# A change to a kernel

A Trainium2 kernel in Tile. Each change is traced through the code before it is run; then its result is given, and at the end why.

## The inputs

From the reference program:

~~~python
D_MODEL = 1024
BATCH = 1
SEQ = 1024
DEPTH = 2
HEAD_DIM = 64
SWA_HEADS = 6
SWA_KV_HEADS = 2
SWA_GROUP = SWA_HEADS // SWA_KV_HEADS
WINDOW = 128
POOL_WINDOWS = (2, 4, 8, 16)
POOL_GROUP_DIM = 64
POOL_DIM = POOL_GROUP_DIM * len(POOL_WINDOWS)
MLA_HEADS = 6
Q_LORA = 256
KV_LORA = 128
QK_NOPE = 64
QK_ROPE = 32
V_HEAD = 64
QK_HEAD = QK_NOPE + QK_ROPE
ROPE_THETA = 10000.0
Q_BLOCK = 128
N_BUCKETS = 32
MAX_DISTANCE = 128
SWA_Q_DIM = SWA_HEADS * HEAD_DIM
SWA_KV_DIM = SWA_KV_HEADS * HEAD_DIM
MLA_OUT_DIM = MLA_HEADS * V_HEAD
IN_SPLITS = (SWA_Q_DIM, SWA_KV_DIM, SWA_KV_DIM, POOL_DIM, Q_LORA, KV_LORA, QK_ROPE)
IN_DIM = sum(IN_SPLITS)
MIX_DIM = SWA_Q_DIM + POOL_DIM + MLA_OUT_DIM
D_FF = -(-8 * D_MODEL // (3 * 256)) * 256
EPS = 1e-6
kernel_name = "hybrid_swa_pool_mla_block"
_drawn_inputs = setup_inputs
def setup_inputs(seed: int = 0) -> dict:
    key = jax.random.key(seed)
    ks = iter(jax.random.split(key, 32))
    f32 = jnp.float32
    def dense(shape, fan_in):
        return jax.random.normal(next(ks), shape, f32) * fan_in ** -0.5
    def gain(shape):
        return 1.0 + 0.02 * jax.random.normal(next(ks), shape, f32)
    x = jax.random.normal(next(ks), (BATCH, SEQ, D_MODEL), f32)
    offsets = jax.random.randint(next(ks), (BATCH, 1), 0, 4096, dtype=jnp.int32)
    positions = offsets + jnp.arange(SEQ, dtype=jnp.int32)[None, :]
    return {
        "x": x,
        "positions": positions,
        "rel_bias": 0.5 * jax.random.normal(next(ks), (N_BUCKETS, SWA_HEADS), f32),
        "attn_norm": gain((DEPTH, D_MODEL)),
        "w_in": dense((DEPTH, D_MODEL, IN_DIM), D_MODEL),
        "swa_q_gain": gain((DEPTH, HEAD_DIM)),
        "swa_k_gain": gain((DEPTH, HEAD_DIM)),
        "swa_sinks": 0.5 * jax.random.normal(next(ks), (DEPTH, SWA_HEADS), f32),
        "pool_w": dense((DEPTH, len(POOL_WINDOWS), POOL_GROUP_DIM, POOL_GROUP_DIM), POOL_GROUP_DIM),
        "pool_scale": gain((DEPTH, POOL_DIM)),
        "mla_q_a_gain": gain((DEPTH, Q_LORA)),
        "mla_w_qb": dense((DEPTH, Q_LORA, MLA_HEADS * QK_HEAD), Q_LORA),
        "mla_kv_a_gain": gain((DEPTH, KV_LORA)),
        "mla_w_kvb": dense((DEPTH, KV_LORA, MLA_HEADS * (QK_NOPE + V_HEAD)), KV_LORA),
        "mla_q_nope_gain": gain((DEPTH, QK_NOPE)),
        "mla_q_rope_gain": gain((DEPTH, QK_ROPE)),
        "mla_k_nope_gain": gain((DEPTH, QK_NOPE)),
        "mla_k_rope_gain": gain((DEPTH, QK_ROPE)),
        "w_out": dense((DEPTH, MIX_DIM, D_MODEL), MIX_DIM),
        "ffn_norm": gain((DEPTH, D_MODEL)),
        "w_gate": dense((DEPTH, D_MODEL, D_FF), D_MODEL),
        "w_up": dense((DEPTH, D_MODEL, D_FF), D_MODEL),
        "w_down": dense((DEPTH, D_FF, D_MODEL), D_FF),
    }
def setup_inputs(seed=0):
    import zlib
    import numpy as np
    out = dict(_drawn_inputs(seed))
    spreads = {}
    factors = {'attn_norm': 4.373,
     'swa_q_gain': 8.0,
     'swa_k_gain': 8.0,
     'swa_sinks': 64.0,
     'pool_scale': 4.764,
     'mla_q_a_gain': 8.0,
     'mla_kv_a_gain': 8.0,
     'mla_q_nope_gain': 8.0,
     'mla_q_rope_gain': 8.0,
     'mla_k_nope_gain': 8.0,
     'mla_k_rope_gain': 8.0,
     'ffn_norm': 3.028}
    for name, (base, spread) in spreads.items():
        noise = np.random.default_rng([zlib.crc32(name.encode()), seed]).standard_normal(out[name].shape)
        drawn = base * np.exp(spread * noise) if base else spread * noise
        out[name] = __import__('jax').numpy.asarray(drawn.astype(out[name].dtype))
    for name, factor in factors.items():
        out[name] = (out[name] * factor).astype(out[name].dtype)
    return out
~~~

## The kernel

This version passes the check below. Parts that the changes do not touch are left out, as marked.

~~~python
import decimal
from contextlib import ExitStack, nullcontext
from itertools import chain
import numpy as np
import concourse.bass as bass
import concourse.tile as tile
from concourse import mybir
from concourse._compat import with_exitstack
F32 = mybir.dt.float32
F32R = mybir.dt.float32r
I32 = mybir.dt.int32
BF16 = mybir.dt.bfloat16
AF = mybir.ActivationFunctionType
ALU = mybir.AluOpType
AX = mybir.AxisListType
PSUM = bass.MemoryType.PSUM
DRAM = bass.MemoryType.DRAM
P = 128
S = 1024
D = 1024
NT = S // P
KT = D // P
IN = 1312
FF = 2816
NF = FF // P
DEPTH = 2
EPS = 1e-6
NEG = -1.0e30
TWO_PI = 6.283185307179586
@with_exitstack
def trunk(ctx: ExitStack, tc: tile.TileContext, A, out):
    nc = tc.nc
    ve, sc, gp, te, sy = nc.vector, nc.scalar, nc.gpsimd, nc.tensor, nc.sync
    def pool(stack, name, bufs=1, space=None, side=None):
        kw = {}
        if space is not None:
            kw["space"] = space
        if side is not None:
            kw["side"] = side
        if space != DRAM:
            kw["reuse_waits"] = "tile"
        return stack.enter_context(tc.tile_pool(name=name, bufs=bufs, **kw))
    def f(ap):
        return ap.bitcast(F32)
    def split(hi, lo, src):
        sc.copy(hi, src)
        ve.tensor_tensor(out=lo, in0=src, in1=f(hi), op=ALU.subtract)
    def mm3(dst, terms, first=True, last=True):
        n = len(terms)
        for i, (a, b) in enumerate(terms):
            te.matmul(dst, a, b, start=first and i == 0, stop=last and i == n - 1)
    def bcast(row, n):
        return row.unsqueeze(0).to_broadcast([P, n])
    cst = pool(ctx, "cst")
    dram = pool(ctx, "dram", space=DRAM)
    ident = cst.tile([P, P], F32, name="ident")
    nhalf = cst.tile([P, 32], F32, name="nhalf")
    gp.memset(nhalf, -0.5)
    cmask = cst.tile([P, P], F32R, name="cmask")
    identr = cst.tile([P, P], F32R, name="identr")
    invc = cst.tile([P, 2, 16], F32, name="invc")
    sinks = cst.tile([P, DEPTH, 6], F32, name="sinks")
    pscale = cst.tile([P, DEPTH, 2], F32, name="pscale")
    gq = cst.tile([P, DEPTH], F32, name="gq")
    gk = cst.tile([P, DEPTH], F32, name="gk")
    gm = cst.tile([P, DEPTH], F32, name="gm")
    gmk = cst.tile([P, DEPTH], F32, name="gmk")
    bias = cst.tile([P, 6, 256], F32, name="bias")
    cosT = cst.tile([P, NT, 16], F32, name="cosT")
    sinT = cst.tile([P, NT, 16], F32, name="sinT")
    krr = cst.tile([P, NT, 32], F32, name="krr")
    rc = cst.tile([P, NT, 2], F32, name="rc")
    rn = cst.tile([P, NT], F32, name="rn")
    xm = cst.tile([P, NT, KT, P], F32, name="xm")
# ... lines 75 to 78 left out
    xres = dram.tile([S, D], F32, name="xres")
    for l in range(DEPTH):
        xsrc = A["x"][0] if l == 0 else xres
        G = dict(
            ident=ident, xm=xm, xrow=xrow, krr=krr, rc=rc, cosT=cosT, sinT=sinT, bias=bias, sinks=sinks,
            pscale=pscale, invc=invc, nhalf=nhalf, gq=gq, gm=gm, cmask=cmask, identr=identr, rn=rn, xsrc=xsrc, dram=dram)
        phase1(nc, tc, A, l, pool, split, f, bcast, G, (gq, gk, gmk, dram) if l == 0 else None)
        phase2(nc, tc, A, l, pool, split, f, bcast, G)
        phase34(nc, tc, A, l, pool, split, f, bcast, G, xres, out)
def rstd_of(nc, ms, n, nhalf):
    nc.gpsimd.tensor_scalar(out=ms, in0=ms, scalar1=EPS, scalar2=None, op0=ALU.add)
    nc.gpsimd.tensor_tensor(out=ms, in0=ms, in1=nhalf[:, 0:n], op=ALU.pow)
    return ms
def rope(nc, pl, side, dst, src, tabs, t, heads, eng):
    C, Sn = tabs
    sh = [P, heads, 16]
    full = [P, heads, 32]
    a = pl.tile([P, 6, 32], F32, name="ropea", tag="ropea" + side)[:, 0:heads]
    b = pl.tile([P, 6, 32], F32, name="ropeb", tag="ropeb" + side)[:, 0:heads]
    eng.tensor_tensor(out=a, in0=src, in1=C[:, t].unsqueeze(1).to_broadcast(full), op=ALU.mult)
    eng.tensor_tensor(out=b[:, :, 0:16], in0=src[:, :, 16:32],
                      in1=Sn[:, t, 0:16].unsqueeze(1).to_broadcast(sh), op=ALU.mult)
    eng.tensor_tensor(out=b[:, :, 16:32], in0=src[:, :, 0:16],
                      in1=Sn[:, t, 16:32].unsqueeze(1).to_broadcast(sh), op=ALU.mult)
    eng.tensor_tensor(out=dst, in0=a, in1=b, op=ALU.add)
def tables(nc, tc, load, A, bcast, early, one, ps, kr5, G, more):
# ... lines 105 to 107 left out
    rel = one.tile([P, 6], F32, name="rel")
    gp.memset(rel, NEG)
    sy.dma_start(rel[0:32], A["rel_bias"])
    hot = one.tile([P, 512], F32, name="hot", tag="qk")[:, 0:384]
    sy.dma_start(hot[0:33], A["hot"])
    flip = one.tile([P, 4, 128], F32, name="flip", tag="dup")
    sy.dma_start(flip[:, 0], A["flip"])
    acc = ps.tile([P, 512], F32, name="po")
# ... lines 116 to 118 left out
    rows = dram.tile([6, 384], F32, name="rows")
    sy.dma_start(rows.rearrange("h (a b) -> h a b", a=3), vec)
    base = rows[0:6, 0:256]
    T = kr5.bitcast(F32).rearrange("p a b c -> p (a b c)")
# ... lines 123 to 125 left out
    for i in range(3):
        acc = ps.tile([P, 512], F32, name="po")
        c = slice(512 * i, 512 * i + 512)
        te.matmul(acc, flip[:, 0], T[:, c], start=True, stop=True)
        sc.copy(b2[:, c], acc)
    with tc.issue_after(load.ins):
# ... lines 132 to 141 left out
        mask = one.tile([P, P], F32, name="mask", tag="ub")
# ... lines 143 to 150 left out
    slots = [early.tile([P, 4, NT, 16], F32, name="rr", tag="raw", bufs=5) for _ in range(5)]
# ... lines 152 to 158 left out
    def tmp():
        return free.pop(0)
    def rnd(src, scale):
        a = tmp()
        ve.tensor_scalar(out=a, in0=src, scalar1=scale, scalar2=None, op0=ALU.mult)
        ve.tensor_scalar(out=a, in0=a, scalar1=MAGIC, scalar2=None, op0=ALU.add)
        ve.tensor_scalar(out=a, in0=a, scalar1=MAGIC, scalar2=None, op0=ALU.subtract)
        return a
    def fma(x, k, y, o=None):
        o = tmp() if o is None else o
        ve.scalar_tensor_tensor(out=o, in0=x, scalar=float(k), in1=y, op0=ALU.mult, op1=ALU.add)
        return o
    def cut(v, bits):
        m = 2.0 ** bits
        return float(np.floor(v * m) / m)
    MAGIC = float(3 << 22)
# ... lines 175 to 189 left out
    for p in (p1, p2, p3):
        fma(n0, -p, a0, a0)
    turns = None
    for cnt, sz in ((n2, 2 ** 20), (n1, 2 ** 10)):
        fr = (decimal.Decimal(sz) / pi2) % 1
        ch = cut(float(fr), 11)
        cl = float(np.float32(float(fr - decimal.Decimal(ch))))
        big = tmp()
        ve.tensor_scalar(out=big, in0=cnt, scalar1=ch, scalar2=None, op0=ALU.mult)
        whole = rnd(big, 1.0)
        ve.tensor_tensor(out=big, in0=big, in1=whole, op=ALU.subtract)
        fma(cnt, cl, big, big)
        if turns is None:
            turns = big
        else:
            ve.tensor_tensor(out=turns, in0=turns, in1=big, op=ALU.add)
    tw = rnd(turns, 1.0)
    ve.tensor_tensor(out=turns, in0=turns, in1=tw, op=ALU.subtract)
    r = fma(turns, TWO_PI, a0)
    LIM = 3.1415925
    free = [n2, n1, n0, a1] + free
    def wrap(v):
        up, dn = tmp(), tmp()
        ve.tensor_scalar(out=up, in0=v, scalar1=float(np.pi), scalar2=None, op0=ALU.is_gt)
        ve.tensor_scalar(out=dn, in0=v, scalar1=-float(np.pi), scalar2=None, op0=ALU.is_lt)
        fma(up, -TWO_PI, v, v)
        fma(dn, TWO_PI, v, v)
        ve.tensor_scalar(out=up, in0=v, scalar1=LIM, scalar2=-LIM, op0=ALU.min, op1=ALU.max)
        return up
    rs = tmp()
    s = wrap(r)
    sc.activation(sinT, s, AF.Sin)
    ve.tensor_scalar(out=rs, in0=r, scalar1=float(np.pi / 2), scalar2=None, op0=ALU.add)
    c = wrap(rs)
    sc.activation(cosT, c, AF.Sin)
def phase1(nc, tc, A, l, pool, split, f, bcast, G, setup):
    ve, sc, gp, te, sy = nc.vector, nc.scalar, nc.gpsimd, nc.tensor, nc.sync
    cosT, sinT = G["cosT"], G["sinT"]
    ident, xm, xrow, krr = G["ident"], G["xm"], G["xrow"], G["krr"]
    with ExitStack() as ph:
        early = pool(ph, f"p1e_{l}")
# ... lines 231 to 236 left out
        ps_mm = pool(ph, f"p1mm_{l}", bufs=2, space=PSUM)
        ps_sc = pool(ph, f"p1sc_{l}", bufs=2, space=PSUM)
        ps_th = pool(ph, f"p1th_{l}", bufs=1, space=PSUM)
        ps_ta = pool(ph, f"p1ta_{l}", bufs=1, space=PSUM)
        ps_tp = pool(ph, f"p1tp_{l}", bufs=1, space=PSUM)
        ps_o = pool(ph, f"p1o_{l}", bufs=1, space=PSUM)
        gn = early.tile([P, KT], F32, name="gn")
        with tc.high_priority() if l == 0 else nullcontext():
            sy.dma_start(gn, A["attn_norm"][l].rearrange("(k p) -> p k", p=P))
        gkr = ev.tile([P, 32], F32, name="gkr")
        sy.dma_start(gkr, bcast(A["mla_k_rope_gain"][l], 32))
        wB = [[wp.tile([P, IN - 512], F32R, name=f"wb{i}{k}") for k in range(KT)] for i in range(2)]
        wA = [[wp.tile([P, 512], F32R, name=f"wa{i}{k}") for k in range(KT)] for i in range(2)]
        def wcol(i, k, c0, n):
            return wA[i][k][:, c0 : c0 + n] if c0 < 512 else wB[i][k][:, c0 - 512 : c0 - 512 + n]
        hTs, rows = {}, {}
        behind = []
        def head(t):
            junk = early.tile([P, D], BF16, name="junk")
            ms = early.tile([P, 1], F32, name="ms1", bufs=3)
            sc.activation(junk, xrow[t], AF.Square, scale=1.0 / 32.0, accum_out=ms)
            rows[t] = rstd_of(nc, ms, 1, G["nhalf"])
            hT = hTs[t] = hp.tile([P, 2, KT, P], F32R, name="hT")
            for h in range(2):
                tp = ps_th.tile([P, 4, P], F32, name="th")
                for j in range(4):
                    te.transpose(tp[:, j], xm[:, t, 4 * h + j], ident)
                split(hT[:, 0, 4 * h : 4 * h + 4], hT[:, 1, 4 * h : 4 * h + 4], tp)
        with tc.high_priority() if l == 0 else nullcontext():
            if l == 0:
                head(0)
            for i, (c0, n) in enumerate(((0, 512), (512, 400), (912, 400))):
                for k in range(KT):
                    raw = early.tile([P, 512], F32, name="raw", bufs=5)[:, 0:n]
                    load = sy.dma_start(raw, A["w_in"][l, k * P : (k + 1) * P, c0 : c0 + n])
                    hi, lo = wcol(0, k, c0, n), wcol(1, k, c0, n)
                    g = gn[:, k : k + 1]
                    sc.activation(hi, raw, AF.Copy, scale=g)
                    ve.scalar_tensor_tensor(out=lo, in0=raw, scalar=g, in1=f(hi), op0=ALU.mult, op1=ALU.subtract)
                if l == 0 and i == 1:
                    sy.dma_start(xrow[1], A["x"][0, P : 2 * P, :])
        kr5 = one.tile([P, 2, 2, 3 * P], F32R, name="kr5")
# ... lines 279 to 283 left out
        pwr = two.tile([P, 264 * 3], F32, name="pwr", tag="Pt")[:, 0:256].rearrange("p (a b) -> p a b", a=2)
# ... lines 285 to 288 left out
        pwh = one.tile([P, 2, P], F32R, name="pwh")
        pwl = one.tile([P, 2, P], F32R, name="pwl")
        split(pwh, pwl, pwr)
        vprev = None
        uprev = None
        for t in range(NT):
            if t not in hTs:
                with tc.issue_after(behind[t - 2].ins) if l == 0 and t > 1 else nullcontext():
                    head(t)
            hT, r = hTs[t], rows[t]
            def proj(c0, n):
                acc = ps_mm.tile([P, 512], F32, name="acc")
                for k in range(KT):
                    hi, lo = wcol(0, k, c0, n), wcol(1, k, c0, n)
                    te.matmul(acc[:, 0:n], hT[:, 0, k], hi, start=k == 0, stop=False)
                    te.matmul(acc[:, 0:n], hT[:, 0, k], lo, start=False, stop=False)
                    te.matmul(acc[:, 0:n], hT[:, 1, k], hi, start=False, stop=k == KT - 1)
                return acc
            slot = 1 + t % 2
            acc = proj(0, 512)
            qk = ev.tile([P, 512], F32, name="qk")
            behind.append(sc.activation(qk, acc, AF.Copy, scale=r))
            sq = ev.tile([P, 8, 64], F32, name="sq")
            sc.activation(sq.rearrange("p a b -> p (a b)"), qk, AF.Square, scale=0.125)
            ms8 = three.tile([P, 8], F32, name="ms8")
            ve.tensor_reduce(ms8, sq, AX.X, ALU.add)
            r8 = rstd_of(nc, ms8, 8, G["nhalf"])
            qs = two.tile([P, 6, P], F32R, name="qs")
            gqc = G["gq"][:, l : l + 1]
            for b in range(2):
                dup = ev.tile([P, 4, 2, 64], F32, name="dup")
# ... lines 320 to 323 left out
                tp = ps_ta.tile([P, 4, P], F32, name="ta")
                for j in range(4):
                    te.transpose(tp[:, j], dup[:, j].rearrange("p a c -> p (a c)"), ident)
                nq = 4 if b == 0 else 2
                dst = qs[:, 4 * b : 4 * b + nq]
                sc.activation(dst, tp[:, 0:nq], AF.Copy, scale=gqc)
                ve.scalar_tensor_tensor(
                    out=dst[64:128], in0=tp[64:128, 0:nq], scalar=gqc[64:128], in1=f(dst[64:128]),
                    op0=ALU.mult, op1=ALU.subtract)
            kc = slice(slot * P, slot * P + P)
            split(kr5[:, 0, :, kc], kr5[:, 1, :, kc], tp[:, 2:4])
            if slot == 2:
                gp.tensor_copy(kr5[:, :, :, 0:P], f(kr5[:, :, :, 2 * P : 3 * P]))
            acc = proj(512, 512)
            vt = three.tile([P, 2, 2, 64], F32R, name="vt")
# ... lines 339 to 342 left out
            ub = ev.tile([P, 256], F32, name="ub")
            sc.activation(ub, acc[:, 128:384], AF.Copy, scale=r)
            ms4 = three.tile([P, 4], F32, name="ms4")
            cn = ev.tile([P, 416], F32, name="cn")
# ... lines 347 to 349 left out
            jk = ev.tile([P, 256], F32, name="jk")
            for i, (c0, n) in enumerate(((0, 256), (256, 128), (384, 32))):
                sc.activation(jk[:, 0:n], cn[:, c0 : c0 + n], AF.Square, scale=float(n) ** -0.5,
                              accum_out=ms4[:, i : i + 1])
            r3 = rstd_of(nc, ms4[:, 0:3], 3, G["nhalf"])
            gp.tensor_copy(G["rc"][:, t], r3[:, 0:2])
            krn = ev.tile([P, 32], F32, name="krn")
            ve.scalar_tensor_tensor(out=krn, in0=cn[:, 384:416], scalar=r3[:, 2:3], in1=gkr, op0=ALU.mult, op1=ALU.mult)
            kt = ev.tile([P, 4, 16], F32, name="kt")
            for i, (a, tb) in enumerate(((0, cosT), (16, sinT), (0, sinT), (16, cosT))):
                gp.tensor_tensor(out=kt[:, i], in0=krn[:, a : a + 16], in1=tb[:, t], op=ALU.mult)
            gp.tensor_tensor(out=krr[:, t, 0:16], in0=kt[:, 0], in1=kt[:, 1], op=ALU.subtract)
            gp.tensor_tensor(out=krr[:, t, 16:32], in0=kt[:, 2], in1=kt[:, 3], op=ALU.add)
            tp = ps_ta.tile([P, 4, P], F32, name="ta")
            for j in range(3):
                te.transpose(tp[:, j], cn[:, j * P : (j + 1) * P], ident)
            sc.copy(xm[:, t, 5:8], tp[:, 0:3])
            if t % 2 == 0:
                uT = two.tile([P, 2, 16 + 2 * P], F32, name="uT")
                if t == 0:
                    gp.memset(uT[:, :, 0:16], 0.0)
                else:
                    gp.tensor_copy(uT[:, :, 0:16], uprev[:, :, 2 * P : 2 * P + 16])
            tp = ps_ta.tile([P, 4, P], F32, name="ta")
            for j in range(2):
                te.transpose(tp[:, j], ub[:, j * P : (j + 1) * P], ident)
            c0 = 16 + (t % 2) * P
            sc.copy(uT[:, :, c0 : c0 + P], tp[:, 0:2])
            if t % 2 == 1:
                W = 16 + 2 * P
                for k in range(2):
                    u = uT[:, k]
                    sa = one.tile([P, W], F32, name="sa")
                    sb = one.tile([P, W], F32, name="sb")
                    gp.tensor_tensor(out=sa[:, 1:W], in0=u[:, 1:W], in1=u[:, 0 : W - 1], op=ALU.add)
                    if k == 1:
                        gp.tensor_tensor(out=sb[:, 3:W], in0=sa[:, 3:W], in1=sa[:, 1 : W - 2], op=ALU.add)
                        gp.tensor_tensor(out=sa[:, 7:W], in0=sb[:, 7:W], in1=sb[:, 3 : W - 4], op=ALU.add)
                    st = 3 if k == 0 else 15
                    hs = (st + 1) // 2
                    gp.tensor_tensor(out=sb[64:128, st:W], in0=sa[64:128, st:W],
                                     in1=sa[64:128, st - hs : W - hs], op=ALU.add)
                    dd = one.tile([P, 2 * P], F32, name="dd")
                    for g, src in ((2 * k, sa), (2 * k + 1, sb)):
                        p0 = 64 * (g % 2)
                        pr = slice(p0, p0 + 64)
                        wv = 1.0 / (2 << g)
                        ve.scalar_tensor_tensor(
                            out=dd[pr], in0=src[pr, 16:W], scalar=wv, in1=u[pr, 16:W],
                            op0=ALU.mult, op1=ALU.subtract)
                        if t == 1:
                            hd = one.tile([P, 16], F32, name="hd")
                            gp.tensor_tensor(out=hd[pr], in0=src[pr, 16:32], in1=G["invc"][pr, k], op=ALU.mult)
                            gp.tensor_tensor(out=dd[pr, 0:16], in0=hd[pr], in1=u[pr, 16:32], op=ALU.subtract)
                    dh = one.tile([P, 2 * P], F32R, name="dh")
                    dl = one.tile([P, 2 * P], F32R, name="dl")
                    split(dh, dl, dd)
                    po = ps_o.tile([P, 512], F32, name="po")
                    te.matmul(po[:, 0 : 2 * P], pwh[:, k], dh, start=True, stop=False)
                    te.matmul(po[:, 0 : 2 * P], pwh[:, k], dl, start=False, stop=False)
                    te.matmul(po[:, 0 : 2 * P], pwl[:, k], dh, start=False, stop=True)
                    sc.activation(xm[:, t - 1 : t + 1, 3 + k], po[:, 0 : 2 * P].rearrange("p (a b) -> p a b", a=2),
                                  AF.Copy, scale=G["pscale"][:, l, k : k + 1])
                uprev = uT
            k0 = (slot - 1) * P if t else slot * P
            nk = 256 if t else 128
            mx = three.tile([P, 6], F32, name="mx")
            sm = three.tile([P, 6], F32, name="sm")
            for g in range(2):
                gs = slice(3 * g, 3 * g + 3)
                Pt = two.tile([P, 3, 264], F32, name="Pt")
                gp.tensor_copy(Pt[:, :, nk : nk + 1], G["sinks"][:, l, gs].unsqueeze(2))
                for i0, ni in ((0, 2), (2, 1)):
                    s = ps_sc.tile([P, 2, 256], F32, name="s")
# ... lines 424 to 427 left out
                    h0 = 3 * g + i0
                    ve.tensor_tensor(out=Pt[:, i0 : i0 + ni, 0:nk], in0=s[:, 0:ni, 0:nk],
                                     in1=G["bias"][:, h0 : h0 + ni, 256 - nk : 256], op=ALU.add)
                ve.tensor_reduce(mx[:, gs], Pt[:, :, 0 : nk + 1], AX.X, ALU.max, negate=True)
                for i in range(3):
                    h = 3 * g + i
                    sc.activation(Pt[:, i, 0 : nk + 1], Pt[:, i, 0 : nk + 1], AF.Exp, bias=mx[:, h : h + 1],
                                  accum_out=sm[:, h : h + 1])
                ve.reciprocal(sm[:, gs], sm[:, gs])
                for i in range(3):
                    h = 3 * g + i
                    sc.activation(Pt[:, i, 0:nk], Pt[:, i, 0:nk], AF.Copy, scale=sm[:, h : h + 1])
                po = ps_o.tile([P, 512], F32, name="po")
                nb = nk // P
                for b in range(nb):
                    tp = ps_tp.tile([P, 4, P], F32, name="tp")
                    for i in range(3):
                        te.transpose(tp[:, i], Pt[:, i, b * P : (b + 1) * P], ident)
                    pT = two.tile([P, 2, 3, P], F32R, name="pT")
                    split(pT[:, 0], pT[:, 1], tp[:, 0:3])
                    vv = (vt if b == nb - 1 else vprev)[:, g].rearrange("p a d -> p (a d)")
                    te.matmul(po[:, 0:384], vv, pT[:, 0].rearrange("p a b -> p (a b)"), start=b == 0, stop=False)
                    te.matmul(po[:, 0:384], vv, pT[:, 1].rearrange("p a b -> p (a b)"), start=False, stop=b == nb - 1)
                ob = one.tile([P, 384], F32, name="ob")
                sc.copy(ob[0:64], po[64:128, 0:384])
                ve.tensor_tensor(out=xm[64 * g : 64 * g + 64, t, 0:3], in0=po[0:64, 0:384].rearrange("p (a b) -> p a b", a=3),
                                 in1=ob[0:64].rearrange("p (a b) -> p a b", a=3), op=ALU.add)
            vprev = vt
def phase2(nc, tc, A, l, pool, split, f, bcast, G):
    ve, sc, gp, te, sy = nc.vector, nc.scalar, nc.gpsimd, nc.tensor, nc.sync
    ident, xm, krr = G["ident"], G["xm"], G["krr"]
    gm = G["gm"][0:96, l : l + 1]
    with ExitStack() as ph:
        gw = pool(ph, f"p2g2_{l}", bufs=2)
        late = pool(ph, f"p2e_{l}")
        two = pool(ph, f"p2b_{l}", bufs=2)
        four = pool(ph, f"p2d_{l}", bufs=4)
        tmp = pool(ph, f"p2t_{l}")
        one = pool(ph, f"p2_{l}")
        kv = [pool(ph, f"p2kv_{l}")]
        fst = ExitStack()
        fill = pool(fst, f"p2f_{l}")
        st = ExitStack()
        ps_g = pool(st, f"p2g_{l}", space=PSUM)
        ps_sc = pool(st, f"p2sc_{l}", bufs=2, space=PSUM)
        ps_tp = pool(st, f"p2tp_{l}", bufs=2, space=PSUM)
        ps_o = pool(st, f"p2o_{l}", space=PSUM)
        qbh = one.tile([P, 2, 576], F32R, name="qbh")
        qbl = one.tile([P, 2, 576], F32R, name="qbl")
        kvh = one.tile([P, 768], F32R, name="kvh")
        kvl = one.tile([P, 768], F32R, name="kvl")
        gc = one.tile([P, 3], F32, name="gc")
        sy.dma_start(gc[:, 0:2], A["mla_q_a_gain"][l].rearrange("(k p) -> p k", p=P))
        sy.dma_start(gc[:, 2:3], A["mla_kv_a_gain"][l].rearrange("(k p) -> p k", p=P))
        def wsplit(hi, lo, src, d, g):
            hi, lo = (x.rearrange("p (h d) -> p h d", d=d) for x in (hi, lo))
            sc.activation(hi, src, AF.Copy, scale=g)
            ve.scalar_tensor_tensor(out=lo, in0=src, scalar=g, in1=f(hi), op0=ALU.mult, op1=ALU.subtract)
        for a in range(2):
            raw = gw.tile([P, 576], F32, name="rawkv", tag="kqn" + "ab"[a])
            sy.dma_start(raw[:, 0:384], A["mla_w_kvb"][l, :, 384 * a : 384 * a + 384])
            w = raw[:, 0:384].rearrange("p (h d) -> p h d", h=3)
            for b in range(2):
                c = slice(384 * b + 192 * a, 384 * b + 192 * a + 192)
                wsplit(kvh[:, c], kvl[:, c], w[:, :, 64 * b : 64 * b + 64], 64, gc[:, 2:3])
        for k in range(2):
            raw = gw.tile([P, 576], F32, name="rawqb", tag="kqn" + "ab"[k])
# ... lines 495 to 499 left out
        def room(a):
            kTs.append([[kv[a].tile([P, 3, 512], F32R, name=f"kT{i}{b}") for b in range(2)] for i in range(2)])
            vT.extend(kv[a].tile([P, 6, 2, 64], F32R, name=f"vT{t}") for t in range(4))
        room(0)
        def kT(i, h, c0, n):
            return kTs[c0 // 512][i][h // 3][0:96, h % 3, c0 % 512 : c0 % 512 + n]
        q2 = {}
        g32 = one.tile([P, 32], F32, name="g32")
# ... lines 508 to 512 left out
        C = one.tile([P, NT, 32], F32, name="C")
        Sn = one.tile([P, NT, 32], F32, name="Sn")
        gp.tensor_tensor(out=C[:, :, 0:16], in0=cosT, in1=g1, op=ALU.mult)
        gp.tensor_tensor(out=C[:, :, 16:32], in0=cosT, in1=g2, op=ALU.mult)
        gp.tensor_tensor(out=Sn[:, :, 0:16], in0=sinT, in1=g2, op=ALU.mult)
        gp.tensor_scalar(out=Sn[:, :, 0:16], in0=Sn[:, :, 0:16], scalar1=-1.0, scalar2=None, op0=ALU.mult)
        gp.tensor_tensor(out=Sn[:, :, 16:32], in0=sinT, in1=g1, op=ALU.mult)
        def gen(t):
            ts = slice(t % 4 * P, t % 4 * P + P)
            kth = kTs[t // 4]
            side = "ab"[t % 2]
            rq, rkv = G["rc"][:, t, 0:1], G["rc"][:, t, 1:2]
            ch = tmp.tile([P, 3, P], F32R, name="ch", tag="ch" + side)
            cl = tmp.tile([P, 3, P], F32R, name="cl", tag="cl" + side)
            split(ch, cl, xm[:, t, 5:8])
            qT = q2[t] = [four.tile([P, 6, P], F32R, name=f"qT{i}") for i in range(2)]
            def prod(kts, wh, wl, c0, n):
                acc = ps_g.tile([P, 512], F32, name="acc", tag="g" + side)
                for j, k in enumerate(kts):
                    e = j == len(kts) - 1
                    w = slice(c0, c0 + n)
                    te.matmul(acc[:, 0:n], ch[:, k], wh(k)[:, w], start=j == 0, stop=False)
                    te.matmul(acc[:, 0:n], ch[:, k], wl(k)[:, w], start=False, stop=False)
                    te.matmul(acc[:, 0:n], cl[:, k], wh(k)[:, w], start=False, stop=e)
                return acc
            ms = gw.tile([P, 18], F32, name="ms18", tag="ms" + side)
            def raw_head(dst, acc, n, d, c0, r):
                sq = tmp.tile([P, 384], F32, name="sq2", tag="sq2" + side)
                sc.activation(dst, acc[:, 0:n].rearrange("p (h d) -> p h d", h=6), AF.Copy, scale=r)
                sc.activation(sq[:, 0:n].rearrange("p (h d) -> p h d", h=6), dst, AF.Square, scale=float(d) ** -0.5)
                ve.tensor_reduce(ms[:, c0 : c0 + 6], sq[:, 0:n].rearrange("p (h d) -> p h d", h=6), AX.X, ALU.add)
            def normed(dst, c0, d):
                gp.tensor_tensor(out=dst, in0=dst, in1=ms[:, c0 : c0 + 6].unsqueeze(2).to_broadcast([P, 6, d]), op=ALU.mult)
            kn = gw.tile([P, 6, 96], F32, name="kn", tag="kqn" + side)
# ... lines 547 to 552 left out
            qn = gw.tile([P, 6, 96], F32, name="qn", tag="kqn" + side)
# ... lines 554 to 556 left out
            qr = tmp.tile([P, 6, 32], F32, name="qr", tag="qr" + side)
# ... lines 558 to 569 left out
            for b in range(2):
                hs = slice(3 * b, 3 * b + 3)
                tp = ps_g.tile([P, 512], F32, name="tp", tag="g" + side)
                for j in range(3):
                    te.transpose(tp[0:96, j * P : (j + 1) * P], kn[:, 3 * b + j], ident)
                src = tp[0:96, 0:384].rearrange("p (h c) -> p h c", h=3)
                split(kth[0][b][0:96, :, ts], kth[1][b][0:96, :, ts], src)
            yield 1
            for b in range(2):
                hs = slice(3 * b, 3 * b + 3)
                tp = ps_g.tile([P, 512], F32, name="tp", tag="g" + side)
                for j in range(3):
                    te.transpose(tp[0:96, j * P : (j + 1) * P], qn[:, 3 * b + j], ident)
                src = tp[0:96, 0:384].rearrange("p (h c) -> p h c", h=3)
                dh = qT[0][0:96, hs]
                dl = qT[1][0:96, hs]
                sc.activation(dh, src, AF.Copy, scale=gm)
                ve.scalar_tensor_tensor(out=dl, in0=src, scalar=gm, in1=f(dh), op0=ALU.mult, op1=ALU.subtract)
        def attn(s, heads):
            qTs = [q2[2 * s], q2[2 * s + 1]]
            for h in heads:
                Ps = []
                for j in range(2):
                    t = 2 * s + j
                    valid = (t + 1) * P
                    mx = four.tile([P, 2], F32, name="mx")
                    sm = four.tile([P, 2], F32, name="sm")
                    Pt = four.tile([P, S], F32, name="Pt", bufs=5)
                    qh = qTs[j][0][0:96, h]
                    ql = qTs[j][1][0:96, h]
                    wide = ps_sc.tile([P, 1024], F32, name="ss") if s == 3 else None
                    outs = []
                    for i, c0 in enumerate(range(0, valid, 512)):
                        n = min(512, valid - c0)
                        if s == 3:
                            o = wide[:, c0 : c0 + n]
                        else:
                            o = ps_sc.tile([P, 512], F32, name="ss")[:, 0:n]
                            outs.append((o, c0, n))
                        te.matmul(o, qh, kT(0, h, c0, n), start=True, stop=False)
                        if c0 + n == valid:
                            te.matmul(o[:, n - P : n], G["identr"], G["cmask"], start=False, stop=False)
                        te.matmul(o, qh, kT(1, h, c0, n), start=False, stop=False)
                        te.matmul(o, ql, kT(0, h, c0, n), start=False, stop=True)
                        if s < 3:
                            ve.tensor_reduce(mx[:, i : i + 1], o, AX.X, ALU.max, negate=True)
                    if s == 3:
                        outs = [(wide[:, 0:valid], 0, valid)]
                        ve.tensor_reduce(mx[:, 0:1], outs[0][0], AX.X, ALU.max, negate=True)
                    if len(outs) == 2:
                        ve.tensor_tensor(out=mx[:, 0:1], in0=mx[:, 0:1], in1=mx[:, 1:2], op=ALU.min)
                    for i, (o, c0, n) in enumerate(outs):
                        sc.activation(Pt[:, c0 : c0 + n], o, AF.Exp, bias=mx[:, 0:1], accum_out=sm[:, i : i + 1])
                    if len(outs) == 2:
                        ve.tensor_tensor(out=sm[:, 0:1], in0=sm[:, 0:1], in1=sm[:, 1:2], op=ALU.add)
                    sm = sm[:, 0:1]
                    ve.reciprocal(sm, sm)
                    if j == 0:
                        gp.tensor_scalar(out=Pt[:, 0:valid], in0=Pt[:, 0:valid], scalar1=sm, scalar2=None, op0=ALU.mult)
                    else:
                        sc.activation(Pt[:, 0:valid], Pt[:, 0:valid], AF.Copy, scale=sm)
                    Ps.append(Pt)
                po = ps_o.tile([P, 512], F32, name="po")
                for c in range(s + 1):
                    tp = ps_tp.tile([P, 512], F32, name="tp")
                    items = [(a, j) for a in range(2) for j in range(2) if not (c == s and a == 1 and j == 0)]
                    for i, (a, j) in enumerate(items):
                        k = 2 * c + a
                        te.transpose(tp[:, i * P : (i + 1) * P], Ps[j][:, k * P : (k + 1) * P], ident)
                    n = len(items) * P
                    pT = two.tile([P, 2, 512], F32R, name="pT")
                    split(pT[:, 0, 0:n], pT[:, 1, 0:n], tp[:, 0:n])
                    for a in range(2):
                        k = 2 * c + a
                        vv = vT[k][:, h].rearrange("p a d -> p (a d)")
                        o = po[:, 256 - min(256, n - 256 * a) : 256]
                        r = slice(256 * a, min(256 * a + 256, n))
                        te.matmul(o, vv, pT[:, 0, r], start=k == 0, stop=False)
                        te.matmul(o, vv, pT[:, 1, r], start=False, stop=k == 2 * s + 1)
                ob = late.tile([P, 256], F32, name="ob")
                sc.copy(ob[0:64], po[64:128, 0:256])
                r0 = 64 * (h % 2)
                ve.tensor_tensor(
                    out=xm[r0 : r0 + 64, 2 * s : 2 * s + 2, 5 + h // 2],
                    in0=po[0:64, 0:256].rearrange("p (a b) -> p a b", a=2),
                    in1=ob[0:64].rearrange("p (a b) -> p a b", a=2), op=ALU.add)
        def both(s):
            streams = [gen(2 * s), gen(2 * s + 1)] if s < 4 else []
            while streams:
                for g in list(streams):
                    if next(g, None) is None:
                        streams.remove(g)
                yield 1
        xp = [G["dram"].tile([P, D], F32, name=f"xp{l}{t}") for t in range(NT)]
        def rows(raw, k, c):
            if k < 3:
                sy.dma_start(raw[0:64], A["w_out"][l, 64 * k : 64 * k + 64, c])
                sy.dma_start(raw[64:128], A["w_out"][l, 64 * k + 192 : 64 * k + 256, c])
            else:
                sy.dma_start(raw, A["w_out"][l, k * P : (k + 1) * P, c])
        def outmm(po, mh, ml, wo, nk):
            for k in range(nk):
                wh, wl = wo[k]
                te.matmul(po, mh[:, k], wh, start=k == 0, stop=False)
                te.matmul(po, mh[:, k], wl, start=False, stop=False)
                te.matmul(po, ml[:, k], wh, start=False, stop=k == nk - 1)
        def early_out():
            for n in range(2):
                c = slice(512 * n, 512 * n + 512)
                wo = []
                for k in range(5):
                    raw = fill.tile([P, 512], F32, name="raw3", bufs=2)
                    rows(raw, k, c)
                    w = fill.tile([P, 2, 512], F32R, name=f"wo{k}")
                    split(w[:, 0], w[:, 1], raw)
                    wo.append((w[:, 0], w[:, 1]))
                for t in range(NT):
                    xt = fill.tile([P, 512], F32, name="xt", bufs=3)
                    sy.dma_start(xt, G["xsrc"][t * P : (t + 1) * P, c])
                    mh = fill.tile([P, 2, 5, P], F32R, name="mh")
                    split(mh[:, 0], mh[:, 1], xm[:, t, 0:5])
                    po = ps_sc.tile([P, 512], F32, name="po3", bufs=1)
                    outmm(po, mh[:, 0], mh[:, 1], wo, 5)
                    ve.tensor_tensor(out=xt, in0=xt, in1=po, op=ALU.add)
                    sy.dma_start(xp[t][:, c], xt)
        def late_out():
            spots = [(four, "qT0", 4), (four, "qT1", 4)] * 2 + [(gw, "kqna", 2), (gw, "kqnb", 2)] * 2
            spots = [(p.tile([P, 512], F32R, name="wot", tag=tag, bufs=b)) for p, tag, b in spots]
            for tag in ("qbh", "qbl"):
                w = one.tile([P, 2, 512], F32R, name="wot", tag=tag)
                spots += [w[:, 0], w[:, 1]]
            wo = {}
            for k in range(3):
                for n in range(2):
                    raw = one.tile([P, 512], F32, name="raw3", tag=("kvh", "kvl")[n])
                    rows(raw, 5 + k, slice(512 * n, 512 * n + 512))
                    wo[n, k] = spots.pop(0), spots.pop(0)
                    split(wo[n, k][0], wo[n, k][1], raw)
            for t in range(NT):
                side = "ab"[t % 2]
                mh = tmp.tile([P, 3, P], F32R, name="ch", tag="ch" + side)
                ml = tmp.tile([P, 3, P], F32R, name="cl", tag="cl" + side)
                split(mh, ml, xm[:, t, 5:8])
                row = G["xrow"][t]
                sy.dma_start(row, xp[t])
                for n in range(2):
                    c = slice(512 * n, 512 * n + 512)
                    po = (ps_f if t < 6 else ps_tp).tile([P, 512], F32, name="tp")
                    outmm(po, mh, ml, [wo[n, k] for k in range(3)], 3)
                    ve.tensor_tensor(out=row[:, c], in0=row[:, c], in1=po, op=ALU.add)
                junk = one.tile([P, D], BF16, name="junk2", tag=("kvh", "kvl")[t % 2])
                ms = G["rn"][:, t : t + 1]
                sc.activation(junk, row, AF.Square, scale=1.0 / 32.0, accum_out=ms)
                rstd_of(nc, ms, 1, G["nhalf"])
        for _ in both(0):
            pass
        for s in range(4):
            if s == 1:
                with tc.high_priority(offset=-3000):
                    early_out()
                fst.close()
                kv.append(pool(ph, f"p2kw_{l}"))
                room(1)
            nxt = both(s + 1)
            for h in range(6):
                attn(s, (h,))
# ... lines 736 to 738 left out
            if s == 1:
                st.close()
                st = ExitStack()
                ps_g = pool(st, f"p2gr_{l}", space=PSUM)
                ps_sc = pool(st, f"p2scr_{l}", bufs=3, space=PSUM)
                ps_tp = pool(st, f"p2tpr_{l}", bufs=2, space=PSUM)
                ps_o = pool(st, f"p2or_{l}", space=PSUM)
            if s == 2:
                st.close()
                ps_sc = pool(ph, f"p2sd_{l}", bufs=2, space=PSUM)
                ps_f = pool(ph, f"p2fq_{l}", space=PSUM)
                ps_tp = pool(ph, f"p2tq_{l}", bufs=2, space=PSUM)
                ps_o = pool(ph, f"p2q_{l}", space=PSUM)
        late_out()
def phase34(nc, tc, A, l, pool, split, f, bcast, G, xres, out):
    ve, sc, gp, te, sy = nc.vector, nc.scalar, nc.gpsimd, nc.tensor, nc.sync
    ident, xm, xrow, xsrc = G["ident"], G["xm"], G["xrow"], G["xsrc"]
    last = l == DEPTH - 1
    with ExitStack() as ph:
        keep = pool(ph, f"p34_{l}", side="right")
        hT = keep.tile([P, 2, KT, S], F32R, name="hT2")
        wr = pool(ph, f"p4r_{l}", bufs=4)
        gt = pool(ph, f"p4t_{l}", bufs=3)
        wd = pool(ph, f"p4d_{l}", bufs=3)
        sg = pool(ph, f"p4s_{l}", bufs=2)
        wg = pool(ph, f"p4g_{l}", bufs=4)
        ps_gu = pool(ph, f"p4gu_{l}", bufs=5, space=PSUM)
        ps_d = pool(ph, f"p4dn_{l}", bufs=3, space=PSUM)
        gn = wd.tile([P, 2, D], F32, name="gn2", tag="wdn")[:, 0]
        sy.dma_start(gn, bcast(A["ffn_norm"][l], D))
        def norm(ts):
            for i, t in enumerate(ts):
                if i % 2 == 0:
                    xn2 = gt.tile([P, 2, S], F32, name="xn", tag="gT")
                xn = xn2[:, i % 2]
                ve.scalar_tensor_tensor(out=xn, in0=xrow[t], scalar=G["rn"][:, t : t + 1], in1=gn,
                                        op0=ALU.mult, op1=ALU.mult)
                for h in range(2):
                    tp = ps_d.tile([P, 4, P], F32, name="tp", tag="dn")
                    for j in range(4):
                        k = 4 * h + j
                        te.transpose(tp[:, j], xn[:, k * P : (k + 1) * P], ident)
                    ks, c = slice(4 * h, 4 * h + 4), slice(t * P, (t + 1) * P)
                    split(hT[:, 0, ks, c], hT[:, 1, ks, c], tp)
        def weights(f0):
            ws = []
            for nm in ("w_gate", "w_up"):
                raw = wr.tile([P, KT, P], F32, name="raw4")
                sy.dma_start(raw, A[nm][l, :, f0 * P : (f0 + 1) * P].rearrange("(k p) c -> p k c", p=P))
                w = wg.tile([P, 2, KT, P], F32R, name="wgu")
                split(w[:, 0], w[:, 1], raw)
                ws.append(w)
            raw = wr.tile([P, KT, P], F32, name="raw4")
            sy.dma_start(raw, A["w_down"][l, f0 * P : (f0 + 1) * P, :].rearrange("p (k c) -> p k c", c=P))
            w = wd.tile([P, 2, D], F32R, name="wdn")
            split(w[:, 0].rearrange("p (k c) -> p k c", c=P), w[:, 1].rearrange("p (k c) -> p k c", c=P), raw)
            return ws[0], ws[1], w
        def gate(ws, gT, n):
            c = slice(512 * n, 512 * n + 512)
            accs = []
            for w in ws[0:2]:
                acc = ps_gu.tile([P, 512], F32, name="gu")
# ... lines 801 to 805 left out
            sl = sg.tile([P, 512], F32, name="sl")
            sc.activation(sl, accs[0], AF.Silu)
            ve.tensor_tensor(out=sl, in0=sl, in1=accs[1], op=ALU.mult)
            split(gT[:, 0, c], gT[:, 1, c], sl)
        def gateup(f0):
            ws = weights(f0)
            gT = gt.tile([P, 2, S], F32R, name="gT")
            for n in range(2):
                gate(ws, gT, n)
            return gT, ws[2]
        def first():
            norm(range(0, 4))
            w0 = weights(0)
            gT0 = gt.tile([P, 2, S], F32R, name="gT")
            gate(w0, gT0, 0)
            norm(range(4, 8))
            w1 = weights(1)
            gT1 = gt.tile([P, 2, S], F32R, name="gT")
            gate(w1, gT1, 0)
            gate(w0, gT0, 1)
            gate(w1, gT1, 1)
            return [(gT0, w0[2]), (gT1, w1[2])]
        def down(items, final):
            for t in range(NT):
                for n in range(2):
                    c = slice(512 * n, 512 * n + 512)
                    ts = slice(t * P, (t + 1) * P)
                    acc = ps_d.tile([P, 512], F32, name="dn")
                    m = len(items)
                    for i, (gT, w) in enumerate(items):
                        te.matmul(acc, gT[:, 0, ts], w[:, 0, c], start=i == 0, stop=False)
                        te.matmul(acc, gT[:, 0, ts], w[:, 1, c], start=False, stop=False)
                        te.matmul(acc, gT[:, 1, ts], w[:, 0, c], start=False, stop=i == m - 1)
                    ve.tensor_tensor(out=xrow[t][:, c], in0=xrow[t][:, c], in1=acc, op=ALU.add)
                if final:
                    dst = out[0] if last else xres
                    sy.dma_start(dst[t * P : (t + 1) * P, :], xrow[t])
        ready = first()
# ... lines 844 to 848 left out
_INS = [
# ... lines 850 to 854 left out
def _constants():
    ident = np.eye(P, dtype=np.float32)
    i = np.arange(P)
    cmask = np.where(i[None, :] <= i[:, None], 0.0, -(2.0 ** 100)).astype(np.float32)
    invc = np.zeros((P, 2, 16), np.float32)
    for g in range(4):
# ... lines 861 to 865 left out
    for j in range(384):
        dist = 255 - j
        if 0 <= dist < 128:
            if dist < 16:
                b = dist
            else:
                v = np.log(np.float32(dist) / np.float32(16)) / np.float32(np.log(8.0)) * np.float32(16)
                b = min(16 + int(v), 31)
            hot[b, j] = 1.0
        else:
            hot[32, j] = 1.0
    return {"ident": ident, "flip": ident[::-1].copy(), "cmask": cmask, "invc": invc, "invf": invf, "hot": hot}
def kernel(**inputs):
# ... lines 879 to 884 left out
    for name, a in vals.items():
        arrays[f"in_{name}_dram"] = a
        aps[name] = nc.dram_tensor(
            f"in_{name}_dram", a.shape, mybir.dt.from_np(a.dtype), kind="ExternalInput"
        ).ap()
    o = nc.dram_tensor("out_0_dram", (1, S, D), F32, kind="ExternalOutput").ap()
# ... lines 891 to 895 left out
~~~

## The check

Each version is built for the chip and then run in the instruction-level simulator with its race detector on. The run must end, and the outputs must be finite and agree with the reference within bounds. A version can fail by a data race, a semaphore race, a deadlock, NaN or inf, wrong values, a read of memory that it has not written, or a refusal by the build. The simulator fills memory that was never written with NaN and refuses most reads of bytes that still belong to an earlier tile. Tile gives a tile its slot at its first write; tiles of one tag take their slots in the order in which the code first writes them, while other ready work may be reordered; a deadlock over slots is found when the kernel is built.

## Change 1, to the kernel above

~~~diff
--- before.py
+++ after.py
@@ -458,9 +458,10 @@
     ident, xm, krr = G["ident"], G["xm"], G["krr"]
     gm = G["gm"][0:96, l : l + 1]
     with ExitStack() as ph:
-        gw = pool(ph, f"p2g2_{l}", bufs=2)
         late = pool(ph, f"p2e_{l}")
         two = pool(ph, f"p2b_{l}", bufs=2)
+        five = pool(ph, f"p2p_{l}", bufs=5)
+        gw = pool(ph, f"p2g2_{l}", bufs=2)
         four = pool(ph, f"p2d_{l}", bufs=4)
         tmp = pool(ph, f"p2t_{l}")
         one = pool(ph, f"p2_{l}")
@@ -594,7 +595,7 @@
                     valid = (t + 1) * P
                     mx = four.tile([P, 2], F32, name="mx")
                     sm = four.tile([P, 2], F32, name="sm")
-                    Pt = four.tile([P, S], F32, name="Pt", bufs=5)
+                    Pt = five.tile([P, S], F32, name="Pt")
                     qh = qTs[j][0][0:96, h]
                     ql = qTs[j][1][0:96, h]
                     wide = ps_sc.tile([P, 1024], F32, name="ss") if s == 3 else None
@@ -709,12 +710,14 @@
                 side = "ab"[t % 2]
                 mh = tmp.tile([P, 3, P], F32R, name="ch", tag="ch" + side)
                 ml = tmp.tile([P, 3, P], F32R, name="cl", tag="cl" + side)
-                split(mh, ml, xm[:, t, 5:8])
+                for k in (slice(0, 3),) if t < 6 else (slice(0, 2), slice(2, 3)):
+                    split(mh[:, k], ml[:, k], xm[:, t, 5 + k.start : 5 + k.stop])
                 row = G["xrow"][t]
                 sy.dma_start(row, xp[t])
+                wide = ps_sc.tile([P, 1024], F32, name="ss") if t >= 6 else None
                 for n in range(2):
                     c = slice(512 * n, 512 * n + 512)
-                    po = (ps_f if t < 6 else ps_tp).tile([P, 512], F32, name="tp")
+                    po = ps_f.tile([P, 512], F32, name="tp") if t < 6 else wide[:, c]
                     outmm(po, mh, ml, [wo[n, k] for k in range(3)], 3)
                     ve.tensor_tensor(out=row[:, c], in0=row[:, c], in1=po, op=ALU.add)
                 junk = one.tile([P, D], BF16, name="junk2", tag=("kvh", "kvl")[t % 2])
@@ -758,19 +761,18 @@
         keep = pool(ph, f"p34_{l}", side="right")
         hT = keep.tile([P, 2, KT, S], F32R, name="hT2")
         wr = pool(ph, f"p4r_{l}", bufs=4)
-        gt = pool(ph, f"p4t_{l}", bufs=3)
-        wd = pool(ph, f"p4d_{l}", bufs=3)
+        nx = pool(ph, f"p4n_{l}", bufs=2)
+        wg = pool(ph, f"p4g_{l}", bufs=4)
+        gt = pool(ph, f"p4t_{l}", bufs=2)
+        wd = pool(ph, f"p4d_{l}", bufs=2)
         sg = pool(ph, f"p4s_{l}", bufs=2)
-        wg = pool(ph, f"p4g_{l}", bufs=4)
         ps_gu = pool(ph, f"p4gu_{l}", bufs=5, space=PSUM)
         ps_d = pool(ph, f"p4dn_{l}", bufs=3, space=PSUM)
-        gn = wd.tile([P, 2, D], F32, name="gn2", tag="wdn")[:, 0]
+        gn = nx.tile([P, D], F32, name="gn2", bufs=1)
         sy.dma_start(gn, bcast(A["ffn_norm"][l], D))
         def norm(ts):
-            for i, t in enumerate(ts):
-                if i % 2 == 0:
-                    xn2 = gt.tile([P, 2, S], F32, name="xn", tag="gT")
-                xn = xn2[:, i % 2]
+            for t in ts:
+                xn = nx.tile([P, D], F32, name="xn")
                 ve.scalar_tensor_tensor(out=xn, in0=xrow[t], scalar=G["rn"][:, t : t + 1], in1=gn,
                                         op0=ALU.mult, op1=ALU.mult)
                 for h in range(2):
~~~

### Trace

1. The hunks in order.
 - Phase 2 pools: `gw` moves behind `late` and `two`; a new pool `five` (bufs=5) appears.
 - `attn`: `Pt` moves from `four` with `bufs=5` to `five`.
 - `late_out`: `split` of `mh`/`ml` becomes two pieces for t=6 and 7. Their output accumulators move from `ps_tp` to the halves of a `[P, 1024]` tile named `ss` in `ps_sc`.
 - Phase 3/4 pools: new `nx` (bufs=2); `wg` moves forward; `gt` and `wd` drop from 3 slots to 2.
 - `gn` and `xn` leave the tags `wdn` and `gT` for `nx`.

2. Phase 2 space. `Pt` is 1024 × 4 = 4096 bytes, five slots, 20 KiB, both before and after. `gw` keeps its tags and bufs. The sum of phase 2 is unchanged; only addresses move. `five` is defined before `attn` uses it, and `attn` is its only printed user. `late_out` still asks `(four, "qT0", 4)` and `(gw, "kqna", 2)`, whose pools, tags and buffer counts are as in `gen`. This closes at the lines `five = pool(ph, f"p2p_{l}", bufs=5)` and `Pt = five.tile(...)`.

3. Does `five` rotate safely? Each head writes two `Pt` tiles and reads them in its own transposes; up to five may be live. At s=3, heads 0 and 1 take four slots, and head 2 takes the fifth and then one of head 0's, after head 0's transposes. That is the same count as before, and no head needs more than two at once.

4. The split slices. For t=0 the tuple is `(slice(0, 3),)`, giving `mh[:, 0:3]` from `xm[:, 0, 5:8]`. For t=6 it gives `mh[:, 0:2]` from `xm[:, 6, 5:7]`, then `mh[:, 2:3]` from `xm[:, 6, 7:8]`. All three planes are written and sources match. `lo` reads `f(hi)` of the same slice just written. The loop name `k` hides nothing: `outmm` has its own `k`, and `[wo[n, k] for k in range(3)]` binds its own.

5. Which `ps_sc` does `late_out` see? It is a closure over phase 2's variable and is called after the s loop, so it sees the pool made at `if s == 2`: `p2sd`, bufs=2. At s=3 `attn` writes `[P, 1024]` tiles `ss` there, two banks a slot, four banks. `ps_f` has one, `ps_tp` two, `ps_o` one: eight in all. The new `wide` has the same shape and name, so no bank is added.

6. Bank rules in `wide`. n=0 writes columns 0 to 511, 2048 bytes, one bank; n=1 writes the next bank. Each `outmm` starts with `start=k == 0`. By the Trainium skill's PSUM page, a first matmul clears written bits only in the bank that holds its output, so the n=1 group does not touch the n=0 sum. VectorE reading bank one while TensorE fills bank two is access to different banks, which that page says runs clean. One PSUM operand plus `row` in SBUF is legal for `tensor_tensor`.

7. Could the split form a circle of slots? For t=6, `mh[:, 0:2]` can be written after heads 0 to 3, and a matmul with k=0 or 1 can then want a `wide` slot. Tiles of the tag `ss` are first written in code order, so both of head 5's `ss` tiles come first. `wide` of t=6 takes the slot of head 5, j=0, once its exp has read it. The k=2 matmul then needs `xm[:, 6, 7]`, which heads 4 and 5 write; their remaining work needs `Pt`, `tp`, `po` and `pT`, never another `ss`. `wide` of t=7 takes the other slot after the j=1 exp. No cycle there. The tags `cha` and `cla` wait for t=4's matmuls, which depend on `ps_f` and xm of s=2; also no cycle.

8. Phase 3/4 space. Before: `gt` 3 × 8 KiB and `wd` 3 × 8 KiB, 48 KiB. After: 16 + 16 KiB, plus `xn` 2 × 4 KiB and `gn` 4 KiB, 44 KiB. `keep`, `wr`, `sg` and `wg` are unchanged in size, so the sum falls by 4 KiB.

9. `norm`. `gn` is `[P, D]`, loaded by `bcast(A["ffn_norm"][l], D)` before any use. `xn` is written whole by `scalar_tensor_tensor`, then eight transposes of 128 columns read it: k=0 reads 0 to 127, k=7 reads 896 to 1023. Tile t=2 reuses slot 0 after t=0's transposes. `xn2` is gone from every printed line, and `i` from `norm`. `split` takes `tp` whole into `hT`, as before.

10. `first` with two slots each. `weights(0)` takes `wdn` slot 0 and two slots of `wg`, and `gate` on `w0` writes `gT0` into slot 0; `weights(1)` takes `wdn` slot 1 and the other two of `wg`, and `gate` on `w1` writes `gT1` into slot 1. `gn` and `xn` no longer take any, so nothing in `first` waits for a third. `wr` has four slots against six raw loads; the fifth waits only for the first split. All of `first` runs.

11. After `first` the list `ready` holds two live pairs, filling both `gT` and both `wdn` slots. The third pair's `gT` and `wdn` must wait for `down` on `ready`. Question: does the loop call `gateup(2)` before `down(ready, ...)`, or gather three items into one `down`? Either would hold three pairs, which fitted three slots and would not fit two; first writes in code order would then lead to a deadlock over slots. If `down` comes first and items go in pairs, two slots suffice and only overlap is lost. The loop that follows `ready = first()` is left out, so the order is not known. What is printed, `first` returning a pair and `down` looping over `items`, is consistent with pairs.

12. If pairs hold, trip two: `gateup(2)` splits into `wdn` slot 0 after the last `down` matmul on `w0`, which needs only PSUM slots of `dn` and `xrow`; `gateup(3)` takes slot 1 likewise. The last pair is 20 and 21 of NF=22, and the count divides evenly. No wait leads back.

13. Moved pools over freed phase 2 memory: `nx` and `wg` now lie in lower addresses, where `late`, `two` and `five` were. The pools carry `reuse_waits` and Tile makes the waits from the earlier tiles' accessors. Within one layer phase 2 needs nothing from phase 3/4, so those waits run one way only.

14. Weighing. The riskiest new access in the printed lines is `wide` in `ps_sc`, closed by the code order of the `ss` tiles and the separate banks of its halves. The remaining doubt is the drop of `gt` and `wd` to two slots against the unprinted loop; a deadlock found at build would be the first failure if three pairs are held. No printed line shows such a fault, so the forecast is a pass with that reservation.

Verdict before the run: it passes the check (chance of passing: 70 in 100).

### Result

The version passed the check.

## Why change 1 passed

A near version deadlocked:

~~~text
DeadlockException: Deadlock detected!
Tile wgu_5726 (needed by I-5727, InstTensorCopy from kernel.py::46) is waiting for a slot of tag 'wgu' (without tag= or offset=, a tile's tag is its name) of pool 'p4g_0' (bufs=3); all of that tag's slots are held by wgu_5588, wgu_5593, wgu_5721.
Tile raw4_5910 (needed by I-5911, InstDMACopy from kernel.py::792) is waiting for a slot of tag 'raw4' (without tag= or offset=, a tile's tag is its name) of pool 'p4r_0' (bufs=3); all of that tag's slots are held by raw4_5724, raw4_5900, raw4_5905.
[cut]
~~~

From that version to this one (the hunks that bear on the fault; 3 others are left out):

~~~diff
--- before.py
+++ after.py
@@ -758,18 +761,17 @@
         keep = pool(ph, f"p34_{l}", side="right")
         hT = keep.tile([P, 2, KT, S], F32R, name="hT2")
-        wr = pool(ph, f"p4r_{l}", bufs=3)
-        gt = pool(ph, f"p4t_{l}", bufs=3)
-        wd = pool(ph, f"p4d_{l}", bufs=3)
+        wr = pool(ph, f"p4r_{l}", bufs=4)
+        nx = pool(ph, f"p4n_{l}", bufs=2)
+        wg = pool(ph, f"p4g_{l}", bufs=4)
+        gt = pool(ph, f"p4t_{l}", bufs=2)
+        wd = pool(ph, f"p4d_{l}", bufs=2)
         sg = pool(ph, f"p4s_{l}", bufs=2)
-        wg = pool(ph, f"p4g_{l}", bufs=3)
         ps_gu = pool(ph, f"p4gu_{l}", bufs=5, space=PSUM)
         ps_d = pool(ph, f"p4dn_{l}", bufs=3, space=PSUM)
-        gn = wd.tile([P, 2, D], F32, name="gn2", tag="wdn")[:, 0]
+        gn = nx.tile([P, D], F32, name="gn2", bufs=1)
         sy.dma_start(gn, bcast(A["ffn_norm"][l], D))
         def norm(ts):
-            for i, t in enumerate(ts):
-                if i % 2 == 0:
-                    xn2 = gt.tile([P, 2, S], F32, name="xn", tag="gT")
-                xn = xn2[:, i % 2]
+            for t in ts:
+                xn = nx.tile([P, D], F32, name="xn")
                 ve.scalar_tensor_tensor(out=xn, in0=xrow[t], scalar=G["rn"][:, t : t + 1], in1=gn,
                                         op0=ALU.mult, op1=ALU.mult)
~~~

The place most easily broken is `first`, which holds both weight sets at once. `weights(0)` and `weights(1)` each write two `wgu` tiles. `gate(w0, gT0, 1)`, the last reader of the first two, is written after `gate(w1, gT1, 0)`, and both take `gu` accumulators. Tiles of one tag are first written in code order, so the second set must be resident before the first can be freed. Four slots are needed, and `wg = pool(ph, f"p4g_{l}", bufs=4)` gives four; the change moves that line without cutting it.

The near version had `bufs=3` there. Its message shows the count: `wgu_5726` waits while `wgu_5588`, `wgu_5593` and `wgu_5721` hold the slots, likely both tiles of w0 and the first of w1. The `raw4` wait likely follows from it: `raw4_5724`, likely the source of the blocked copy, and two later loads fill the three slots of `p4r_0`. That the `wgu` wait alone would deadlock with four `raw4` slots is not run.

The rule is Tile's slot rule stated with the check, and the message confirms it; it was found at build, so nothing reached a chip. The `gT` and `wdn` tags, cut to two slots, hold one pair each, since `gn` and `xn` now live in `nx`.

The trace in hindsight. Step 10 decided it: two `wgu` slots for w0 and "the other two" for w1, matching `bufs=4`. It did not state that w0's tiles stay held until `gate(w0, gT0, 1)`, which is why three fail.

Step 13 is only partly right if pools stack in code order: "`nx` and `wg` now lie in lower addresses, where `late`, `two` and `five` were". By the printed tiles, `late`, `two` and `five` fill 1 + 8 + 20 = 29 KiB; `wr` takes 0 to 16 KiB, `nx` 16 to 28, and `wg` begins at 28, so `late` and `two` lie under `wr`, `nx` does lie where `five` was, and `wg` meets only the last 1 KiB of `five`.

Steps 11 and 12 rested on the left-out loop after `ready = first()`; the pass settles that two `gT` and two `wdn` slots suffice. Step 11 also goes too far: a `gateup(2)` written before `down` on `ready` would not by itself deadlock, since that `down` takes only `dn` accumulators, no tag that `gateup` uses, and ready work may be reordered ahead of the waiting `gateup(2)`; one `down` over three items is the order that would need three slots.

To carry over. When a change alters the `bufs` of pools in a software-pipelined kernel, count for each tag the tiles held at once, up to the last reader in code order, and compare with the slots; if the count is higher, ask whether that reader can be reordered ahead of the waiting write, or must come after it, as `gate(w0, gT0, 1)` must.
